# A change to a kernel

A Trainium2 kernel in raw Bass. Each change is traced through the code before it is run; then its result is given, and at the end why.

## The inputs

From the reference program:

~~~python
D_MODEL = 1024
BATCH = 1
SEQ = 1024
DEPTH = 2
DEC_BATCH = 8
DEC_SEQ = 16
PAST_LEN = 256
CHUNK = 64
META = 16
N_HEADS = 16
HEAD_DIM = 64
N_KV_A = 2
WINDOW = 128
WIN_CHUNKS = WINDOW // CHUNK
N_KV_B = 1
N_IDX_HEADS = 8
IDX_DIM = 64
TOPK_MAX = 256
Q_BLOCK = 128
D_FF = 2816
CONV_W = 3
NUM_BUCKETS = 32
MAX_DISTANCE = 128
EPS = 1e-6
N_A = (DEPTH + 1) // 2
N_B = DEPTH // 2
QKV_A = (N_HEADS + 2 * N_KV_A) * HEAD_DIM
QKV_B = (N_HEADS + 2 * N_KV_B) * HEAD_DIM
IN_B = QKV_B + N_IDX_HEADS * IDX_DIM + IDX_DIM + N_IDX_HEADS
SPLIT_B = (N_HEADS * HEAD_DIM, (N_HEADS + N_KV_B) * HEAD_DIM, QKV_B,
           QKV_B + N_IDX_HEADS * IDX_DIM, QKV_B + N_IDX_HEADS * IDX_DIM + IDX_DIM)
kernel_name = "hybrid_swa_sink_dsa_convffn_stream_step"
_drawn_inputs = setup_inputs
def setup_inputs(seed: int = 0) -> dict:
    key = jax.random.key(seed)
    ks = jax.random.split(key, 32)
    f32 = jnp.float32
    nbuf = min(WINDOW, PAST_LEN)
    def nrm(k, shape, scale=1.0):
        return jax.random.normal(k, shape, f32) * scale
    return {
        "x_prompt": nrm(ks[0], (BATCH, SEQ, D_MODEL)),
        "x_sample": nrm(ks[1], (DEC_BATCH, DEC_SEQ, D_MODEL)),
        "cache_meta_k_a": nrm(ks[2], (N_A, DEC_BATCH, META, N_KV_A, HEAD_DIM)),
        "cache_meta_v_a": nrm(ks[3], (N_A, DEC_BATCH, META, N_KV_A, HEAD_DIM)),
        "cache_win_k_a": nrm(ks[4], (N_A, DEC_BATCH, nbuf, N_KV_A, HEAD_DIM)),
        "cache_win_v_a": nrm(ks[5], (N_A, DEC_BATCH, nbuf, N_KV_A, HEAD_DIM)),
        "cache_meta_k_b": nrm(ks[6], (N_B, DEC_BATCH, META, N_KV_B, HEAD_DIM)),
        "cache_meta_v_b": nrm(ks[7], (N_B, DEC_BATCH, META, N_KV_B, HEAD_DIM)),
        "cache_k_b": nrm(ks[8], (N_B, DEC_BATCH, PAST_LEN, N_KV_B, HEAD_DIM)),
        "cache_v_b": nrm(ks[9], (N_B, DEC_BATCH, PAST_LEN, N_KV_B, HEAD_DIM)),
        "cache_kidx_b": nrm(ks[10], (N_B, DEC_BATCH, PAST_LEN, IDX_DIM)),
        "state_conv": nrm(ks[11], (DEPTH, DEC_BATCH, CONV_W - 1, D_FF)),
        "meta_tokens": nrm(ks[12], (META, D_MODEL)),
        "rpe_table": nrm(ks[13], (NUM_BUCKETS, N_HEADS), 0.5),
        "g_attn": 1.0 + nrm(ks[14], (DEPTH, D_MODEL), 0.01),
        "g_ffn": 1.0 + nrm(ks[15], (DEPTH, D_MODEL), 0.01),
        "g_final": 1.0 + nrm(ks[16], (D_MODEL,), 0.01),
        "w_qkv_a": nrm(ks[17], (N_A, D_MODEL, QKV_A), D_MODEL ** -0.5),
        "sinks_a": nrm(ks[18], (N_A, N_HEADS), 0.5),
        "w_o_a": nrm(ks[19], (N_A, N_HEADS * HEAD_DIM, D_MODEL), (N_HEADS * HEAD_DIM) ** -0.5),
        "w_in_b": nrm(ks[20], (N_B, D_MODEL, IN_B), D_MODEL ** -0.5),
        "w_o_b": nrm(ks[21], (N_B, N_HEADS * HEAD_DIM, D_MODEL), (N_HEADS * HEAD_DIM) ** -0.5),
        "w_gate": nrm(ks[22], (DEPTH, D_MODEL, D_FF), D_MODEL ** -0.5),
        "w_up": nrm(ks[23], (DEPTH, D_MODEL, D_FF), D_MODEL ** -0.5),
        "conv_w": nrm(ks[24], (DEPTH, CONV_W, D_FF), CONV_W ** -0.5),
        "conv_b": nrm(ks[25], (DEPTH, D_FF), 0.01),
        "w_down": nrm(ks[26], (DEPTH, D_FF, D_MODEL), D_FF ** -0.5),
    }
def setup_inputs(seed=0):
    import zlib
    import numpy as np
    out = dict(_drawn_inputs(seed))
    spreads = {}
    factors = {'g_attn': 2.943, 'g_ffn': 2.876, 'g_final': 5.714, 'sinks_a': 7.798, 'conv_b': 3.336}
    for name, (base, spread) in spreads.items():
        noise = np.random.default_rng([zlib.crc32(name.encode()), seed]).standard_normal(out[name].shape)
        drawn = base * np.exp(spread * noise) if base else spread * noise
        out[name] = __import__('jax').numpy.asarray(drawn.astype(out[name].dtype))
    for name, factor in factors.items():
        out[name] = (out[name] * factor).astype(out[name].dtype)
    return out
~~~

## The kernel

This version passes the check below. Parts that the changes do not touch are left out, as marked.

~~~python
from contextlib import ExitStack
import numpy as np
import concourse.bass as bass
from concourse import mybir
F32 = mybir.dt.float32
F32R = mybir.dt.float32r
I32 = mybir.dt.int32
I16 = mybir.dt.int16
U16 = mybir.dt.uint16
BF16 = mybir.dt.bfloat16
ALU = mybir.AluOpType
ACT = mybir.ActivationFunctionType
# ... lines 13 to 33 left out
KT = D_MODEL // P
# ... lines 35 to 37 left out
T = MAIN + SAMPLE + 2
NCH = 3
CH = T // NCH
# ... lines 41 to 79 left out
def build(nc, a, out):
    with ExitStack() as ctx:
# ... lines 82 to 107 left out
        whi = [sb(f"w_hi{i}", [P, KT, P], F32R) for i in range(3)]
# ... lines 109 to 196 left out
        tb = [psum(f"ps_tr{i}", [P, 512]) for i in range(2)]
# ... lines 198 to 203 left out
        tr_out = [sem("tr_out_dve"), sem("tr_out_act")]
        w_raw = [sem("w_raw_in0"), sem("w_raw_in1")]
        w_hi_done = sem("w_hi_done")
        w_split = sem("w_split")
        mm_done = sem("gemm_done")
# ... lines 209 to 237 left out
        C_WOB = C_PB + len(proj_b)
        C_FFB = C_WOB + KT
# ... lines 240 to 251 left out
        def last_job(c):
# ... lines 253 to 262 left out
            if c < C_FFB:
                return J_WOB + c - C_WOB
            return ffn_job(J_FFB, c - C_FFB)
# ... lines 266 to 281 left out
        G_X = 21
        G_LOAD = G_X + 3
        G_KV_A = G_LOAD
        G_END_A = G_KV_A + 4
        def width_b(t):
            return META + P * (t + 1)
        G_CTX_A = G_END_A
        G_KI = G_CTX_A + 6
        G_KIS = G_KI + 2
        G_KV_B = G_KIS + DEC_BATCH
        G_END_B = G_KV_B + 3
        G_CTX_B = G_END_B
        G_FIN = G_CTX_B + 6
# ... lines 295 to 570 left out
        def ffn_dve(dve, l, j0):
# ... lines 572 to 606 left out
            def gate(F, u, j, i):
# ... lines 608 to 634 left out
            gate(F0, 0, j0, None)
            up(F0, 0, j0 + 1, None)
            gate(F0 + 1, 1, j0 + 2, None)
# ... lines 638 to 640 left out
            def take_ctx(gi0):
                for gi in (gi0, gi0 + 1):
# ... lines 643 to 645 left out
                    dve.tensor_copy(x3["ctx_rows"][:, 4 * gi * P:4 * gi * P + n], tb[g % 2][0:18, 0:n]).then_inc(tr_out[g % 2], 1)
            def pair(F, jb, i, ctx):
# ... lines 648 to 659 left out
                gate(F + 1, 1, jb + 10, i)
# ... lines 661 to 703 left out
        def tile_masks(t):
            return SRCH_OPS + 1 + max(n for n, (c, _) in enumerate(MASK_STEPS) if c == t - 2)
# ... lines 706 to 716 left out
        def ix_bank(m, p):
            if m >= MIXED:
                return far[p][:, 512 * (m % 2):512 * (m % 2) + 512]
            return tb[p][:] if m % 2 == 0 else ps[m >= MIX][:, p, :]
        def stream_bank(b):
            return po if b % 2 == 0 else tb[0]
# ... lines 723 to 731 left out
        def _(sp):
# ... lines 733 to 740 left out
            def load_ffn(l, c0):
                gate, up = a["w_gate"][l], a["w_up"][l]
# ... lines 743 to 745 left out
                for c, w, f in ((0, gate, 0), (1, up, 0), (2, gate, 1), (3, up, 1)):
                    one(c0 + c, w_cols(w, f * P, P), c0 + c - 1)
                with sp.Fori(0, FT // 2 - 1) as i:
                    f = 2 * i + 2
                    srcs = [gate[:, bass.ds(f * P, P)], None, None, up[:, bass.ds(f * P, P)],
                            gate[:, bass.ds(f * P + P, P)], up[:, bass.ds(f * P + P, P)]]
# ... lines 752 to 760 left out
            def store_ctx(l, g0):
                sp.wait_ge(tr_out[0], (g0 + 7) // 2)
                sp.wait_ge(tr_out[1], (g0 + 6) // 2)
# ... lines 764 to 796 left out
            sp.wait_ge(tr_out[1], 12)
# ... lines 798 to 824 left out
            sp.wait_ge(tr_out[0], (G_KV_A + 3) // 2 + (G_KV_A + 3) % 2)
            sp.wait_ge(tr_out[1], (G_KV_A + 4) // 2)
# ... lines 827 to 892 left out
            for par in range(2):
                g = G_KI + par
                sp.wait_ge(tr_out[g % 2], g // 2 + 1)
# ... lines 896 to 920 left out
            for g in range(G_KV_B + 1, G_KV_B + 3):
                sp.wait_ge(tr_out[g % 2], g // 2 + 1)
# ... lines 923 to 960 left out
            for c in range(C_WOB + 3, C_FFB):
# ... lines 962 to 966 left out
            load_ffn(1, C_FFB)
# ... lines 968 to 971 left out
            for tt in range(9):
                g = G_FIN + 9 + tt
                sp.wait_ge(tr_out[g % 2], g // 2 + 1)
# ... lines 975 to 980 left out
        def _(pool):
            def split(c, n=P, waits=None):
# ... lines 983 to 985 left out
                pool.tensor_copy(whi[c % 3][:, :, 0:n], raw[c % 2][:, :, 0:n]).then_inc(w_hi_done, 1)
                pool.wait_ge(w_hi_done, c + 1)
                pool.tensor_tensor(wlo[c % 3][:, :, 0:n], raw[c % 2][:, :, 0:n],
                                   whi[c % 3][:, :, 0:n].bitcast(F32), ALU.subtract).then_inc(w_split, 1)
# ... lines 990 to 997 left out
            def split_ffn(c0, m):
# ... lines 999 to 1002 left out
                with pool.Fori(0, FT // 2 - 1) as i:
                    for k in range(6):
# ... lines 1005 to 1011 left out
                        pool.tensor_copy(whi[c % 3][:], raw[c % 2][:]).then_inc(w_hi_done, 1)
                        pool.wait_ge(w_hi_done, c + 1 + 6 * i)
                        pool.nop(nofuse=True)
                        pool.tensor_tensor(wlo[c % 3][:], raw[c % 2][:], whi[c % 3][:].bitcast(F32),
# ... lines 1016 to 1085 left out
                split(c)
            pool.wait_ge(s_srow, 2)
            for par in range(2):
                pool.wait_ge(evac[par], (J_WOA - par + 1) // 2)
            pool.wait_ge(first_in, 48)
            pool.memset(first[0:64, :, CW - P + META + 64:288], BIG).then_inc(ca_done, 1)
            for n in range(NU + LAG + 1):
                if n + 2 < NU and is_stream(n + 2):
                    stage_queries(0, n + 2)
                if n < NU:
                    set_sinks(n)
                if n >= LAG + 1:
                    split_output(0, n - LAG - 1)
            split_ffn(C_FFA, 1)
            def scale_rows(i):
                j = J_PB + i
                pool.wait_ge(evac[j % 2], j // 2 + 1)
                dst = x4["kt2"][:] if i == 5 else q[:, i - 6, :]
                pool.tensor_tensor(dst, dst, R[:], ALU.mult).then_inc(p_scaled, 1)
            def set_masks_b():
                pool.wait_ge(parked, 16)
                pool.wait_ge(sq_done, 24)
                pool.wait_ge(xl_done, 24)
                pool.wait_ge(ix_sum, DEC_BATCH)
                m01 = hreg["m01"]
                pool.memset(m01[:], 0.0).then_inc(masks, 1)
                for c in range(6):
                    pool.memset(hreg["scm"][:, sc_off[c + 2]:sc_off[c + 2] + META], 0.0).then_inc(masks, 1)
                pool.wait_ge(masks, 1)
                pool.memset(m01[0:64, 80:144], BIG).then_inc(masks, 1)
                pool.memset(m01[0:64, 144 + 208:416], BIG).then_inc(masks, 1)
                pool.memset(x4["sbias_b"][:, :, 0:P], 0.0).then_inc(zb, 1)
                pool.memset(hreg["sb_vc"][0:96, :], 0.0).then_inc(sv_zero, 1)
            for i, (kind, c0, n) in enumerate(proj_b):
                if i == 1:
                    add_squares(2)
                split(C_PB + i, n)
                if i == 4:
                    pool.wait_ge(tos_in, 16)
                    pool.wait_ge(wi_in, 16 * IDX_HEADS)
                    pool.tensor_tensor(x3["to_stream"][:], x3["to_stream"][:],
                                       x3["wi_rows"][:].unsqueeze(2).to_broadcast([P, DEC_BATCH, P]), ALU.mult).then_inc(tos_scaled, 1)
                if i - 2 >= 5:
                    scale_rows(i - 2)
                if i == 8:
                    set_masks_b()
            for i in range(len(proj_b) - 2, len(proj_b)):
                split(C_WOB + i - len(proj_b) + 2)
                scale_rows(i)
            split(C_WOB + 2)
            pool.wait_ge(p_scaled, 1 + KT)
            pool.memset(rreg["vbd"][:], 0.0).then_inc(vbd_zero, 1)
            pool.memset(rreg["kbd"][:], 0.0).then_inc(kbd_done, 1)
            pool.memset(rreg["comb_s"][:, :, 272:288], 0.0).then_inc(zb, 1)
            pool.wait_ge(kbd_done, 1)
            pool.wait_ge(zb, 2)
            pool.wait_ge(kb_dup, 16)
            for r in range(2):
                pool.tensor_copy(rreg["kbd"][HD * r:HD * (r + 1), META * r:META * (r + 1)],
                                 x4["kt2"][HD * r:HD * (r + 1), 0:META]).then_inc(kbd_done, 1)
            pool.wait_ge(kbd_done, 3)
            pool.wait_ge(bb_in, 16)
            pool.wait_ge(masks, 9)
            add_masks(0)
            for n in range(NU + LAG + 1):
                if n + 2 < NU and is_stream(n + 2):
                    stage_queries(1, n + 2)
                if n + 1 < NU:
                    add_masks(n + 1)
                if n >= LAG + 1:
                    split_output(1, n - LAG - 1)
            split_ffn(C_FFB, 3)
            for k in (1, 3, 5):
                add_one(4, k)
        @block.tensor
        def _(pe):
# ... lines 1162 to 1167 stand in the diff
                    pe.wait_ge(evac[j % 2], j // 2)
                wh, wl = whi[c % 3], wlo[c % 3]
# ... lines 1170 to 1175 stand in the diff
                                pe.matmul(ps[j % 2][0:n, m, 0:ch], w[:, k, 0:n], x_hi[:, k, x0 + m * ch:x0 + (m + 1) * ch],
                                          start=(k == 0 and w is wh), stop=False)
                    for k in range(KT):
                        pe.wait_ge(xl_done, gate + k + 1)
                        for m in range(NCH):
                            mm = pe.matmul(ps[j % 2][0:n, m, 0:ch], wh[:, k, 0:n], x_lo[:, k, x0 + m * ch:x0 + (m + 1) * ch],
                                           start=False, stop=(k == KT - 1))
                    mm.then_inc(mm_done, 1)
                    return
                for k in range(KT):
                    for w, x in ((wh, x_hi), (wh, x_lo), (wl, x_hi)):
                        for m in range(NCH):
                            mm = pe.matmul(ps[j % 2][0:n, m, 0:ch], w[:, k, 0:n], x[:, k, x0 + m * ch:x0 + (m + 1) * ch],
                                           start=(k == 0 and w is wh and x is x_hi), stop=(k == KT - 1 and w is wl))
                        if between is not None and x is x_lo:
                            between(k)
                mm.then_inc(mm_done, 1)
            def square_sum(m, g):
                pe.wait_ge(acc_done, 7 * (m + 1))
                pe.wait_ge(tr_out[0], (g + 1) // 2)
                pe.wait_ge(tr_out[1], g // 2)
                for i in range(NCH):
                    if i == 2:
                        pe.wait_ge(ss_out, 3 * m + 1)
                    pe.matmul(tb[i % 2][:, 0:CH], mean_w[:], x4["acc"][:, i * CH:(i + 1) * CH],
                              start=True, stop=True).then_inc(ss_done, 1)
            def ffn(c0, j0, m, gu0, g_ctx):
                guh, gul = x3["gu_hi"], x3["gu_lo"]
                x0, ch = X0[m // 2], CHL[m // 2]
                gemm(c0, j0, XH, XL, gate=8 * m, l=m // 2)
                square_sum(m, G_END_A if m == 1 else G_END_B)
                for k in range(1, 4):
                    gemm(c0 + k, j0 + k, XH, XL, l=m // 2)
                def job(c, j, i, n_it):
                    pe.wait_ge(w_split, c + 1 + 6 * i)
                    pe.nop(nofuse=True)
                    pe.wait_ge(evac[j % 2], j // 2 + 6 * i)
                    pe.nop(nofuse=True)
                    wh, wl = whi[c % 3], wlo[c % 3]
                    for k in range(KT):
                        for w, x in ((wh, XH), (wh, XL), (wl, XH)):
                            for m_ in range(NCH):
                                mm = pe.matmul(ps[j % 2][:, m_, 0:ch], w[:, k, :], x[:, k, x0 + m_ * ch:x0 + (m_ + 1) * ch],
                                               start=(k == 0 and w is wh and x is XH), stop=(k == KT - 1 and w is wl))
                    mm.then_inc(mm_done, 1)
                def down(c, j, i, f_done):
                    pe.wait_ge(w_split, c + 2 + 6 * i)
                    pe.nop(nofuse=True)
                    pe.wait_ge(gul_done, f_done + 2 * i)
                    pe.nop(nofuse=True)
                    for m_ in range(KT):
                        pe.wait_ge(evac[(j + m_) % 2], (j + m_) // 2 + 6 * i)
                        pe.nop(nofuse=True)
                        for u in range(2):
                            wh, wl = whi[(c + u) % 3], wlo[(c + u) % 3]
                            for w, x in ((wh, guh), (wh, gul), (wl, guh)):
                                for i_ in range(NCH):
                                    mm = pe.matmul(ps[(j + m_) % 2][:, i_, 0:ch], w[:, m_, :], x[:, u, x0 + i_ * ch:x0 + (i_ + 1) * ch],
                                                   start=(u == 0 and w is wh and x is guh), stop=(u == 1 and w is wl))
                        mm.then_inc(mm_done, 1)
                jb = j0 + 4
                with pe.Fori(0, FT // 2 - 2) as i:
                    job(c0 + 4, jb, i, 0)
                    down(c0 + 5, jb + 1, i, gu0 + 2)
                    job(c0 + 7, jb + 9, i, 0)
                    job(c0 + 8, jb + 10, i, 0)
                    job(c0 + 9, jb + 11, i, 0)
                it = FT // 2 - 2
                c, jl = c0 + 4 + 6 * it, jb + 12 * it
                job(c, jl, 0, 0)
                down(c + 1, jl + 1, 0, gu0 + FT - 2)
                ctx_transposes(m // 2, g_ctx, 0)
                job(c + 3, jl + 9, 0, 0)
                ctx_transposes(m // 2, g_ctx, 2)
                job(c + 4, jl + 10, 0, 0)
                job(c + 5, jl + 11, 0, 0)
                ctx_transposes(m // 2, g_ctx, 4)
                last_down(m // 2, c + 6, jl + 12, gu0 + FT)
            def last_down(l, c, j, f_done):
                x0, ch = X0[l], CHL[l]
                def products(m_, u):
                    wh, wl = whi[(c + u) % 3], wlo[(c + u) % 3]
                    guh, gul = x3["gu_hi"], x3["gu_lo"]
                    for w, x in ((wh, guh), (wh, gul), (wl, guh)):
                        for i_ in range(NCH):
                            mm = pe.matmul(ps[(j + m_) % 2][:, i_, 0:ch], w[:, m_, :], x[:, u, x0 + i_ * ch:x0 + (i_ + 1) * ch],
                                           start=(u == 0 and w is wh and x is guh), stop=(u == 1 and w is wl))
                    return mm
                pe.wait_ge(w_split, c + 1)
                pe.wait_ge(gul_done, f_done - 1)
                for m_ in range(2):
                    pe.wait_ge(evac[(j + m_) % 2], (j + m_) // 2)
                    products(m_, 0)
                pe.wait_ge(w_split, c + 2)
                pe.wait_ge(gul_done, f_done)
                for m_ in range(KT):
                    if m_ >= 2:
                        pe.wait_ge(evac[(j + m_) % 2], (j + m_) // 2)
                        products(m_, 0)
                    products(m_, 1).then_inc(mm_done, 1)
            def ctx_transposes(l, g0, gi0):
                pe.wait_ge(conv_step, 3 * FT * l + 3 * min(4 * gi0 + 8, FT))
                for gi in (gi0, gi0 + 1):
                    tr_free(g0 + gi)
# ... lines 1280 to 1289 stand in the diff
                    if g["first"]:
                        pe.wait_ge(p_exp, 2 * (NU * layer + i) + 2)
                    if j >= 2:
                        pe.wait_ge(p_ev[j % 2], j // 2)
                    x = x_of(layer, i)
                    for k, b in enumerate(g["blocks"]):
                        if b == "rinv" and i >= WIDE:
                            pe.wait_ge(p_wide, wide(layer, i))
                            mm = pe.transpose(tb[j % 2][:, P * k:P * (k + 1)],
                                              inverse(layer, i).rearrange("p r d -> p (r d)"), ident[:])
                        elif b == "rinv":
                            pe.wait_ge(p_rinv, NU * layer + i + 1)
                            for r in range(2):
                                mm = pe.matmul(tb[j % 2][HD * r:HD * (r + 1), P * k:P * (k + 1)],
                                               stat(2, i, r).to_broadcast([P, HD]), ident[:], start=True, stop=True)
                        else:
                            c = meta_col(layer, i) if b == "meta" else xcol(layer, i, *b)
                            mm = pe.transpose(tb[j % 2][:, P * k:P * (k + 1)], x[:, c:c + P], ident[:])
                    mm.then_inc(p_tr, 1)
                def products(g):
                    j, i, u = g["j"], g["u"], UNITS[g["u"]]
                    m = NU * layer + i
                    pe.wait_ge(p_ev[j % 2], j // 2 + 1)
                    if g["first"]:
                        single = layer and i >= SINGLE
                        if m >= 2 or single:
                            pe.wait_ge(p_mul, m if single else m - 1)
                        if i == 0:
                            pe.wait_ge(vbd_in, 96 if layer else 64)
                    bank, slot = out_bank(layer, i), pt_slot(layer, g["v"])
                    for k, b in enumerate(g["blocks"]):
                        p = slot[:, P * k:P * (k + 1)]
                        if b == "rinv":
                            continue
                        if b == "meta" and u["b"] is None:
                            for r in range(2):
                                half = slice(HD * r, HD * (r + 1))
                                mm = pe.matmul(bank[half, 0:P], meta_values(u["pr"] // 4)[:, half], p, start=False, stop=True)
                        elif b == "meta":
                            for h in range(1 if layer else KV_A):
                                c = slice(0, P) if layer else slice(HD * h, HD * (h + 1))
                                mm = pe.matmul(bank[:, c], meta_values(h), p[:, c], start=True, stop=True)
                        elif u["b"] is None:
                            r, tile = b
                            mm = pe.matmul(bank[HD * r:HD * (r + 1), 0:P], values(u, tile), p,
                                           start=(tile == key_tiles(layer, u["t"])[0]), stop=False)
                        elif layer:
                            r, tile = b
                            if tile == 0 and r == 0:
                                pe.wait_ge(vb_in, 48 * (u["b"] + 1))
                            mm = pe.matmul(bank[HD * r:HD * (r + 1), 0:P], values(u, tile), p, start=(tile == 0), stop=(tile == 2))
                    if not layer and u["b"] is not None and u["b"] >= 0:
                        r, s2 = g["blocks"][0][0], u["b"] % 2
                        if r == 0:
                            pe.wait_ge(sv_in[s2], 48 * (u["b"] // 2 + 1))
                        for h in range(KV_A):
                            c = slice(HD * h, HD * (h + 1))
                            pe.matmul(bank[HD * r:HD * (r + 1), c], x12["sa_v"][:, s2, c], slot[:, HD * h:HD * (h + 1)],
                                      start=True, stop=False)
                            mm = pe.matmul(bank[HD * r:HD * (r + 1), c], x12["sa_vc"][:, s2, c],
                                           slot[:, P + HD * h:P + HD * (h + 1)], start=False, stop=True)
                    mm.then_inc(p_pv, 1)
                for n in range(NU + LAG):
                    if n == 2:
                        lead()
                    if n < NU:
                        scores(n)
                    gs = AT[layer][n]
                    if gs and gs[0]["keys"] is not None:
                        keys(gs[0])
                        gs = gs[1:]
                    for k in range(0, len(gs), 2):
                        for g in gs[k:k + 2]:
                            transposes(g)
                        for g in gs[k:k + 2]:
                            if g["v"] - 2 >= V0[layer]:
                                products(BY_V[g["v"] - 2])
                for v in range(V_END[layer] - 2, V_END[layer]):
                    products(BY_V[v])
            pe.wait_ge(ident_in, 16)
            pe.wait_ge(gains_in, 48)
            for k in range(KT):
                mm = pe.transpose(tb[0][:, k * 5:(k + 1) * 5], x3["grow"][:, k * P:(k + 1) * P], ident[0:5, 0:5])
            mm.then_inc(pe_tr, 1)
            for g in range(1, G_X):
                tt, kk = divmod(g - 1, 2)
                if kk == 0:
                    pe.wait_ge(x_in[tt], 16)
                tr_free(g)
                for i in range(4):
                    k = 4 * kk + i
                    if tt < 9:
                        mm = pe.transpose(tb[g % 2][:, i * P:(i + 1) * P], x12["x_in"][:, tt, k * P:(k + 1) * P], ident[:])
                    else:
                        mm = pe.transpose(tb[g % 2][:, i * META:(i + 1) * META], x12["m_in"][:, k * P:(k + 1) * P], ident[0:META, 0:META])
                mm.then_inc(pe_tr, 1)
            def constants():
                pe.wait_ge(const_in, 16 * N_CONST)
                for l in range(2):
                    g = G_X + l
                    tr_free(g)
                    for f in range(FT):
                        mm = pe.transpose(tb[g % 2][:, f * 20:(f + 1) * 20], x3["crow"][:, l, f * P:(f + 1) * P], ident[0:20, 0:20])
                    mm.then_inc(pe_tr, 1)
                g = G_X + 2
# ... lines 1395 to 1401 stand in the diff
                gemm(i, J_PA + i, XH, XL, n, gate=0 if i == 0 else None, between=squares_between if i == 1 else None)
                if i == 1:
                    pe.wait_ge(ss_out, 3)
                    constants()
            pe.wait_ge(kdup, 32)
            j = J_PA + 1
            pe.wait_ge(evac[j % 2], j // 2 + 1)
            for gi in range(2):
                g = G_KV_A + gi
                tr_free(g)
                for i in range(4):
                    mm = pe.transpose(tb[g % 2][:, i * P:(i + 1) * P], x4["vf"][:, cols(4 * gi + i)], ident[:])
                mm.then_inc(pe_tr, 1)
            g = G_KV_A + 2
            tr_free(g)
            pe.transpose(tb[g % 2][:, 0:P], x4["vf"][:, 0:P], ident[:])
            pe.transpose(tb[g % 2][:, P:2 * P], x4["vf"][:, MAIN:MAIN + SAMPLE], ident[:]).then_inc(pe_tr, 1)
            g = G_KV_A + 3
            tr_free(g)
            for i, c in enumerate((cols(QT - 1), slice(MAIN, MAIN + SAMPLE), slice(0, P))):
                for kv in range(KV_A):
                    mm = pe.transpose(tb[g % 2][:, i * P + kv * HD:i * P + (kv + 1) * HD], kt_a(kv)[64:128, c], ident[64:128, 64:128])
            mm.then_inc(pe_tr, 1)
            def keys_a(g):
                j, b = g["j"], UNITS[g["keys"]]["b"]
                pe.wait_ge(sa_in[b % 2], 48 * (b // 2 + 1))
                if j >= 2:
                    pe.wait_ge(p_ev[j % 2], j // 2)
                for kv in range(KV_A):
                    d = slice(HD * kv, HD * (kv + 1))
                    for src, rows, c in ((x12["sa_k"], P, 0), (x12["sa_kc"], 32, P)):
                        for p in range(2):
                            mm = pe.matmul(tb[j % 2][HD * p:HD * (p + 1), 160 * kv + c:160 * kv + c + rows],
                                           src[0:rows, b % 2, d], ident[0:rows, 0:rows], start=True, stop=True)
                mm.then_inc(p_tr, 1)
            def scores_a(i):
                u, o = UNITS[i], 512 * (i % 2)
                if i >= 2:
                    pe.wait_ge(p_red, FREE[0][i][i % 2])
                if u["b"] is not None:
                    stream_scores_a(i, u["b"], o)
                    return
                t, pr = u["t"], u["pr"]
                kt = kt_a(pr // 4)
                nw = BAND if t else P
                lhs = [q[HD * r:HD * (r + 1), pr, cols(t)] for r in range(2)]
                keys = [kt[HD * r:HD * (r + 1), :] for r in range(2)]
                c0 = META + P * max(t - 1, 0)
                for r, o_w in ((0, o), (1, o + META)):
                    pe.matmul(far[r][:, o_w:o_w + nw], lhs[r], keys[r][:, c0:c0 + nw], start=True, stop=True)
                for r, o_m in ((0, o + nw), (1, o)):
                    mm = pe.matmul(far[r][:, o_m:o_m + META], lhs[r], keys[r][:, 0:META], start=True, stop=True)
                mm.then_inc(p_sc, 1)
            def stream_scores_a(i, b, o):
                pe.wait_ge(p_q, b + 2)
                if b >= 0:
                    j = KEY_GROUP[0][i]["j"]
                    pe.wait_ge(p_ev[j % 2], j // 2 + 1)
                for p in range(2):
                    r = slice(HD * p, HD * (p + 1))
                    for g in range(KV_A):
                        c = slice(HD * g, HD * (g + 1))
                        k = x4["kts_a"][r, g, :] if b >= 0 else kt_a(g)[r, 0:META]
                        mm = pe.matmul(far[p][c, o:o + unit_width(0, i)], x12["qs_a"][r, c], k, start=True, stop=True)
                mm.then_inc(p_sc, 1)
            pe.wait_ge(kdup, 32)
            for par in range(2):
                pe.wait_ge(evac[par], (J_WOA - par + 1) // 2)
            pe.wait_ge(tr_out[0], (G_END_A + 1) // 2)
            pe.wait_ge(tr_out[1], G_END_A // 2)
            def lead_a():
                pe.wait_ge(w_split, C_WOA + 1)
                keep_busy(C_WOA % 3, po, 20)
            prompt(0, lead_a, scores_a, keys_a, lambda u, tile: x12["vtok"][:, tile, HD * (u["pr"] // 4):HD * (u["pr"] // 4 + 1)],
                   lambda g: rreg["vbd"][:, g, :])
# ... lines 1477 to 1481 left out
            gemm(C_PB, J_PB, XH, XL, HD + IDX_HEADS, gate=16)
# ... lines 1483 to 1486 left out
            for par in range(2):
                g = G_KI + par
                tr_free(g)
                for i, tt in enumerate((range(0, 5), range(5, 9))[par]):
                    c = cols(tt) if tt < 8 else slice(MAIN, MAIN + SAMPLE)
                    mm = pe.transpose(tb[g % 2][:, 72 * i:72 * (i + 1)], x4["kit"][0:72, c], ident[0:72, 0:72])
                mm.then_inc(pe_tr, 1)
            def cached(b):
                g = G_KIS + b
                pe.wait_ge(ki_in[b], 32)
                tr_free(g)
                for i in range(2):
                    mm = pe.transpose(tb[g % 2][:, P * i:P * (i + 1)], ki_cached(b)[:, i, :], ident[:])
# ... lines 1500 to 1510 left out
            def mixed(j):
                m0, m1 = ((0, MIX), (MIX, MIXED))[j - J_MIX]
                def some(k):
                    if k == 0:
                        pe.wait_ge(evac[(j - 1) % 2], (j - 1) // 2 + 1)
                        if j == J_MIX:
                            pe.wait_ge(ki_dup, 16)
                            for g in (G_KIS + DEC_BATCH - 2, G_KIS + DEC_BATCH - 1):
                                pe.wait_ge(tr_out[g % 2], g // 2 + 1)
# ... lines 1520 to 1529 left out
            def stream_products(b):
                if b >= 2:
                    pe.wait_ge(ix_srelu, b - 1)
                bank = stream_bank(b)
                for p in range(2):
                    r = slice(64 * p, 64 * p + 64)
                    lhs = x3["qis"][r, b, :, :].rearrange("p h t -> p (h t)")
                    pe.matmul(bank[r, 0:PAST], lhs, x3["kit_s"][r, b, :], start=True, stop=True)
                    mm = pe.matmul(bank[r, PAST:PAST + DEC_SEQ], lhs, (x4["kit2"] if p else x4["kit"])[r, scols(b)],
# ... lines 1539 to 1559 left out
            for gi in range(3):
# ... lines 1561 to 1563 left out
                tr_free(g)
                if gi:
                    pe.wait_ge(tr_out[(g - 1) % 2], (g - 1) // 2 + 1)
                for i in range(4 if gi < 2 else 2):
                    tt = 4 * gi + i
                    c = cols(tt) if tt < 8 else slice(MAIN, MAIN + SAMPLE) if tt == 8 else slice(0, P)
                    mm = pe.transpose(tb[1][:, P * i:P * (i + 1)], x4["kt2"][:, c], ident[:])
# ... lines 1571 to 1573 left out
            def keys_b(g):
# ... lines 1575 to 1577 left out
                for src, rows, c in ((hreg["sb_k"][:, 0, :], P, 0), (hreg["sb_k"][:, 1, :], P, P), (hreg["sb_kc"][:], META, PAST)):
                    for p in range(2):
                        mm = pe.matmul(tb[j % 2][HD * p:HD * (p + 1), c:c + rows], src, ident[0:rows, 0:rows], start=True, stop=True)
                mm.then_inc(p_tr, 1)
            def stream_scores_b(i, b, o):
                pe.wait_ge(p_q, DEC_BATCH + 1 + b + 2)
                if b >= 0:
                    j = KEY_GROUP[1][i]["j"]
                    pe.wait_ge(p_ev[j % 2], j // 2 + 1)
                for p in range(2):
                    r = slice(HD * p, HD * (p + 1))
                    lhs, x = hreg["qs_b"][r, :], far[p]
                    if b < 0:
                        mm = pe.matmul(x[:, o:o + META], lhs, x4["kt2"][r, 0:META], start=True, stop=True)
                        continue
                    pe.matmul(x[:, o:o + PAST], lhs, hreg["kts_b"][r, 0:PAST], start=True, stop=True)
                    pe.matmul(x[:, o + PAST:o + PAST + DEC_SEQ], lhs, x4["kt2"][r, scols(b)], start=True, stop=True)
                    mm = pe.matmul(x[:, o + 272:o + 288], lhs, hreg["kts_b"][r, PAST:PAST + META], start=True, stop=True)
                mm.then_inc(p_sc, 1)
            def scores_b(i):
                u, free = UNITS[i], FREE[1][i]
                if u["b"] is not None:
                    pe.wait_ge(p_red, free[i % 2])
                    stream_scores_b(i, u["b"], 512 * (i % 2))
                    return
                t, pr = u["t"], u["pr"]
                F, o = far_keys(t), near_at(i)
                lhs = [q[HD * r:HD * (r + 1), pr, cols(t)] for r in range(2)]
                keys = [x4["kt2"][HD * r:HD * (r + 1), :] for r in range(2)]
                nw = BAND if t else P
                f0 = 512 * (i % 2) if t < 3 else 0
                def far_part(c, e):
                    for r in range(2):
                        mm = pe.matmul(far[r][:, f0 + c:f0 + e], lhs[r], keys[r][:, META + c:META + e], start=True, stop=True)
                    return mm
                if t < 3:
                    if i >= 2:
                        pe.wait_ge(p_red, free[i % 2])
                    if F:
                        far_part(0, F)
                else:
                    pe.wait_ge(p_red, free[0])
                    mm = far_part(0, min(F, 512))
                    if t < 6:
                        mm.then_inc(p_sc, 1)
                    pe.wait_ge(p_red, free[1])
                    if F > 512:
                        far_part(512, F)
                for r in range(2):
                    o_w = o + META * (r == 1 and t < 7)
                    mm = pe.matmul(far[r][:, o_w:o_w + nw], lhs[r], keys[r][:, META + F:META + F + nw], start=True, stop=True)
                if t < 7:
                    for r, o_m in ((0, o + nw), (1, o)):
                        mm = pe.matmul(far[r][:, o_m:o_m + META], lhs[r], keys[r][:, 0:META], start=True, stop=True)
                else:
                    if u["n"] == 56:
                        pe.wait_ge(p_mul, NU + SINGLE)
                        pe.wait_ge(kbd_done, 3)
                    else:
                        pe.wait_ge(p_red, free["m"])
                    mm = pe.matmul(near[:, 0:2 * META], q[:, pr, cols(t)], rreg["kbd"][:], start=True, stop=True)
                mm.then_inc(p_sc, 1)
            pe.wait_ge(kb_dup, 16)
            pe.wait_ge(p_scaled, 1 + KT)
            for par in range(2):
                pe.wait_ge(evac[par], (J_WOB - par + 1) // 2)
            pe.wait_ge(tr_out[0], (G_END_B + 1) // 2)
            pe.wait_ge(tr_out[1], G_END_B // 2)
            def lead_b():
                pe.wait_ge(w_split, C_WOB + 1)
                pe.wait_ge(cand_new, CAND["low"] + S2 - 2)
                keep_busy(C_WOB % 3, po, 30)
            prompt(1, lead_b, scores_b, keys_b,
                   lambda u, tile: hreg["kvtok"][:, tile, HD:] if u["b"] is None else (hreg["sb_v"][:, tile, :] if tile < 2 else hreg["sb_vc"][:]),
                   lambda g: rreg["vbd"][:, 0, :])
            pe.wait_ge(pad_done, 2)
            pe.wait_ge(p_out, 2 * NU)
# ... lines 1655 to 1660 stand in the diff
                g = G_FIN + gi
                kk, tt = divmod(gi, 9)
                c = cols(tt) if tt < 8 else slice(MAIN, MAIN + SAMPLE)
                tr_free(g)
                for i in range(4):
                    mm = pe.transpose(tb[g % 2][:, P * i:P * (i + 1)], h[:, 4 * kk + i, c], ident[:])
                mm.then_inc(pe_tr, 1)
            for gi in range(3):
                turn_final(gi)
            pe.wait_ge(acc_done, 7 * 4 + 6)
            pe.wait_ge(sq_done, 8 * 5)
            for tt in range(9):
                c = cols(tt) if tt < 8 else slice(MAIN, MAIN + SAMPLE)
                pe.matmul(far[0][:, tt:tt + 1], x4["acc"][:, c], mean_w[:, 0:1], start=True, stop=False)
                mm = pe.matmul(far[0][:, tt:tt + 1], x4["sq0"][:, c], mean_w[:, 0:1], start=False, stop=True)
            mm.then_inc(mm_done, 1)
            for gi in range(3, 18):
                turn_final(gi)
        def take_rows(eng, copy, g):
            eng.wait_ge(pe_tr, g + 1)
            bank = tb[g % 2]
            if g == 0:
                src, dst = bank[:, 0:40].rearrange("p (k n) -> p k n", k=KT), gT[:]
            elif g < G_X:
                tt, kk = divmod(g - 1, 2)
                if tt < 9:
                    c = cols(tt) if tt < 8 else slice(MAIN, MAIN + SAMPLE)
                    src, dst = bank[:, :].rearrange("p (k n) -> p k n", k=4), h[:, 4 * kk:4 * kk + 4, c]
                else:
                    src = bank[:, 0:4 * META].rearrange("p (k n) -> p k n", k=4)
                    dst = h[:, 4 * kk:4 * kk + 4, 0:META]
            elif g < G_X + 2:
                src, dst = bank[:, 0:20 * FT].rearrange("p (f n) -> p f n", f=FT), convT[:, g - G_X]
            else:
                src, dst = bank[0:HEADS, 0:FLEN], x4["brow"][:]
            copy(dst, src).then_inc(tr_out[g % 2], 1)
        def take_pair_probs(eng, copy, layer, g):
            j, bank, w = g["j"], tb[g["j"] % 2], g["w"]
            eng.wait_ge(p_tr, j + 1)
            if g["keys"] is not None:
                b = UNITS[g["keys"]]["b"]
                if b >= 1:
                    eng.wait_ge(p_sc, SC[layer][STREAM_AT[b - 1]][1])
                dst = hreg["kts_b"][:] if layer else x4["kts_a"][:].rearrange("p g n -> p (g n)")
                copy(dst, bank[:, 0:w]).then_inc(p_ev[j % 2], 1)
                return
            v = g["v"]
            if v - 4 >= V0[layer]:
                eng.wait_ge(p_pv, v - 3)
                old = BY_V[v - 4]
                if old["last"]:
                    eng.wait_ge(p_mul, NU * layer + old["u"] + 1)
            copy(pt_slot(layer, v)[:, 0:w], bank[:, 0:w]).then_inc(p_ev[j % 2], 1)
        def take_kv_a(eng, copy, g):
            eng.wait_ge(pe_tr, g + 1)
            i = g - G_KV_A
            bank = tb[g % 2]
            if i < 2:
                ins = copy(x12["vtok"][:, 4 * i:4 * i + 4, :], bank[:, :].rearrange("p (k n) -> p k n", k=4))
            elif i == 2:
                copy(x12["vmeta"][:], bank[0:META, 0:P])
                ins = copy(rreg["vsam"][:], bank[:, P:2 * P])
            else:
                copy(x12["ktok"][:, 0:2, :], bank[:, 0:2 * P].rearrange("p (k n) -> p k n", k=2))
                ins = copy(x12["ktok"][0:META, 2, :], bank[0:META, 2 * P:3 * P])
            ins.then_inc(tr_out[g % 2], 1)
        @block.scalar
        def _(act):
            def copy(dst, src, scale=1.0):
                return act.activation(dst, src, ACT.Copy, scale=scale)
            def norm(m, j_prev):
                if m == 1:
                    act.wait_ge(stores, 16 * 22)
                def high_part(k):
                    copy(XH[:, k, :], h[:, k, :], gT[:, k, NORM_G[m]:NORM_G[m] + 1]).then_inc(xh_done, 1)
# ... lines 1736 to 1748 left out
                for i in range(NCH if m < 4 else 0):
                    act.wait_ge(ss_done, 3 * m + i + 1)
                    act.activation(R[:, i * CH:(i + 1) * CH], tb[i % 2][:, 0:CH], ACT.Sqrt, bias=eps[:, 0:1]).then_inc(ss_out, 1)
# ... lines 1752 to 1779 left out
            for g in range(1, G_X, 2):
                take_rows(act, copy, g)
            act.wait_ge(tr_out[0], (G_X + 1) // 2)
            act.wait_ge(tr_out[1], G_X // 2)
            act.wait_ge(dve_setup, 3)
            norm(0, 0)
            for g in range(G_X, G_LOAD):
                take_rows(act, copy, g)
            act.wait_ge(mm_done, J_WOA)
            for g in range(G_KV_A, G_END_A):
# ... lines 1790 to 1796 left out
            def take_cached(b):
                g = G_KIS + b
                act.wait_ge(pe_tr, g + 1)
                copy(x3["kit_s"][:, b, :], tb[g % 2][:, 0:PAST]).then_inc(tr_out[g % 2], 1)
# ... lines 1801 to 1835 left out
            def take_kv_b(g):
# ... lines 1837 to 1839 left out
                copy(hreg["kvtok"][:, k:k + m, :], tb[1][:, 0:P * m].rearrange("p (k n) -> p k n", k=m)).then_inc(tr_out[g % 2], 1)
# ... lines 1841 to 1858 left out
            for tt in range(9):
                g = G_FIN + tt
                act.wait_ge(tr_out[g % 2], g // 2 + 1)
# ... lines 1862 to 1864 left out
        def _(dve):
# ... lines 1866 to 1878 left out
            def scale(m):
                for i in range(NCH):
                    dve.wait_ge(ss_out, 3 * m + i + 1)
                    r = R[:, i * CH:(i + 1) * CH]
# ... lines 1883 to 1947 left out
            for g in range(0, G_X, 2):
# ... lines 1949 to 1957 left out
            for i, (kind, c0, _) in enumerate(proj_a):
# ... lines 1959 to 1973 left out
            for g in range(G_KV_A, G_END_A):
# ... lines 1975 to 2017 left out
            def take_qi(i):
# ... lines 2019 to 2023 left out
                o = MAIN - 2 * CH
# ... lines 2025 to 2029 left out
            for par in range(2):
# ... lines 2031 to 2033 left out
                src = tb[g % 2][:, 0:72 * n].rearrange("p (k c) -> p k c", k=n)
                dve.tensor_copy(kitok[:, 5 * par:5 * par + n, 0:HD], src[:, :, 0:HD])
                dve.tensor_scalar(kitok[:, 5 * par:5 * par + n, HD:], src[:, :, HD:], wi_scale, None, ALU.mult).then_inc(tr_out[g % 2], 1)
# ... lines 2037 to 2049 left out
            for g in (G_KI, G_KI + 1):
                dve.wait_ge(tr_out[g % 2], g // 2 + 1)
# ... lines 2052 to 2064 left out
            kk, above, bits_made = tb[0][:, 0:7], tb[0][:, 8:15], F(21)
# ... lines 2066 to 2173 left out
            def reduce_far_b(i, r):
                t = UNITS[i]["t"]
                F = far_keys(t)
# ... lines 2177 to 2222 left out
            for gi in range(18):
                g = G_FIN + gi
# ... lines 2225 to 2231 left out
                if kk == 0:
                    dve.tensor_tensor(y, tb[g % 2][:], gain, ALU.mult).then_inc(tr_out[g % 2], 1)
                else:
                    dve.scalar_tensor_tensor(y, tb[g % 2][:], rs_f[:, tt:tt + 1], gain, ALU.mult, ALU.mult).then_inc(tr_out[g % 2], 1)
# ... lines 2236 to 2259 left out
~~~

## The check

Each version is built for the chip and then run in the instruction-level simulator with its race detector on. The run must end, and the outputs must be finite and agree with the reference within bounds. A version can fail by a data race, a semaphore race, a deadlock, NaN or inf, wrong values, a read of memory that it has not written, or a refusal by the build. The simulator fills memory that was never written with NaN and refuses most reads of bytes that still belong to an earlier tile.

## Change 1, to the kernel above

~~~diff
--- before.py
+++ after.py
@@ -1162,6 +1162,10 @@
             def tr_free(g):
                 if g >= 2:
                     pe.wait_ge(tr_out[g % 2], g // 2)
+            def keep_busy(slot, bank, times):
+                x = whi[slot][:].rearrange("p k n -> p (k n)")
+                for _ in range(times):
+                    pe.matmul(bank[:, 0:CH], whi[slot][:, 0, :], x[:, 0:CH], start=True, stop=True)
             def gemm(c, j, x_hi, x_lo, n=P, gate=None, between=None, l=0):
                 pe.wait_ge(w_split, c + 1)
                 if j >= 2:
@@ -1170,6 +1174,9 @@
                 x0, ch = X0[l], CHL[l]
                 if gate is not None:
                     for k in range(KT):
+                        if k == KT - 1 and gate in (KT, 3 * KT):
+                            pe.wait_ge(tr_out[0], ((G_END_A if l == 0 else G_END_B) + 1) // 2)
+                            keep_busy(c % 3, tb[0], 12)
                         pe.wait_ge(xh_done, gate + k + 1)
                         for w in (wh, wl):
                             for m in range(NCH):
@@ -1280,10 +1287,6 @@
                     for f in range(4 * gi, min(4 * gi + 4, FT)):
                         mm = pe.transpose(tb[(g0 + gi) % 2][0:18, (f - 4 * gi) * P:(f - 4 * gi + 1) * P], cs[:, f, :], ident[:])
                     mm.then_inc(pe_tr, 1)
-            def keep_busy(slot, bank, times):
-                x = whi[slot][:].rearrange("p k n -> p (k n)")
-                for _ in range(times):
-                    pe.matmul(bank[:, 0:CH], whi[slot][:, 0, :], x[:, 0:CH], start=True, stop=True)
             def prompt(layer, lead, scores, keys, values, meta_values):
                 def transposes(g):
                     j, i = g["j"], g["u"]
@@ -1395,7 +1398,9 @@
                 tr_free(g)
                 pe.matmul(tb[g % 2][0:HEADS, 0:FLEN], x3["tab"][:], x3["bsel"][:], start=True, stop=True).then_inc(pe_tr, 1)
             def squares_between(k):
-                if k == 6:
+                if k == KT - 1:
+                    pe.wait_ge(tr_out[0], (G_X + 1) // 2)
+                    keep_busy(1, tb[0], 12)
                     square_sum(0, G_X)
             pe.wait_ge(dve_setup, 1)
             for i, (kind, _, n) in enumerate(proj_a):
@@ -1655,6 +1660,8 @@
             for m_ in range(KT):
                 gemm(C_WOB + m_, J_WOB + m_, OH, XL, l=1)
             ffn(C_FFB, J_FFB, 3, FT, G_CTX_B)
+            tr_free(G_FIN)
+            keep_busy((C_FFB + 65) % 3, tb[G_FIN % 2], 8)
             for par in range(2):
                 pe.wait_ge(evac[par], (J_FIN - par + 1) // 2)
             def turn_final(gi):
~~~

### Trace

1. Hunks in order.
 - (a) `keep_busy` moves up in the PE body, text unchanged.
 - (b) `gemm` at k = 7 with gate 8 or 24 waits on `tr_out[0]`, then issues 12 matmuls from `whi[c % 3]` into `tb[0]`.
 - (c) The old definition goes.
 - (d) `squares_between` fires at k = 7 instead of 6, waits on `tr_out[0]` and runs 12 matmuls from `whi[1]` into `tb[0]` before `square_sum`.
 - (e) After the last `ffn`, `tr_free(G_FIN)` is followed by 8 matmuls from `whi[(C_FFB + 65) % 3]` into `tb[G_FIN % 2]`.

2. Names and operands. `keep_busy` is still local to the PE function and defined before `gemm` and `lead_a`. MAIN comes to 16 + 1024 = 1040, T = 1040 + 128 + 2 = 1170 and CH = 390. The moving operand is columns 0:390 of a 1024-column view, stationary is 128 by 128, and output is 390 fp32 = 1560 bytes, inside one 2 KiB bank. Both operands are F32R in SBUF, output is PSUM. Legal for TensorE.

3. Group numbers: G_X = 21, G_LOAD = G_KV_A = 24, G_END_A = G_CTX_A = 28, G_KI = 34, G_KIS = 36, G_KV_B = 44, G_END_B = G_CTX_B = 47, G_FIN = 53.

4. Hunk (d): is `whi[1]` written over all columns that are read? Columns 0:390 cover k = 0..2 and six columns of k = 3, so a narrow split would leave holes. Job 1 is evacuated into `x4["vf"]`, whose transposes use all 128 partitions, so n = 128; the `proj_a` list itself is left out. `gemm(1)` has passed `pe.wait_ge(w_split, c + 1)`, value 2, so both halves of chunk 1 exist. The next writer of slot 1 is chunk 4; the extra reads precede job 1's `mm_done` on the PE queue. The split's own release wait is left out.

5. Hunk (d): is `tb[0]` free? Wait value is (21 + 1)//2 = 11; even groups 0, 2, ..., 20 are eleven. Groups from 21 on are issued only after `gemm(1)`, 21 to 23 by `constants()`, so 11 is both reachable and exact. Afterwards `square_sum(0, 21)` repeats the wait and overwrites with `start=True`; per the Trainium skill's tensor page, matmuls start and complete in program order. ACT reads only after `ss_done`, which the filler does not increment.

6. Could delaying `square_sum` to k = 7 lock anything? It needs `acc_done` 7 and, at i = 2, `ss_out` 1, which follows its own first `ss_done`. Neither needs `gemm(1)`'s `mm_done`. `between(k)` is still called once at k = 7, after the `x_lo` products. The `ps` accumulation continues with `wl` in other banks, so the `start=True` into `tb[0]` clears no bits of it.

7. Hunk (b): which calls enter? Gates are 0, 8 (m = 1), 16 (`C_PB`) and 24 (m = 3). `C_PB`, whose n is 72, is excluded by `(KT, 3 * KT)`. The two FFN chunks are full width by `one(c0 + c, w_cols(w, f * P, P), ...)`, and `w_split` is waited for.

8. At m = 1 the wait is 29//2 = 14: even groups 0..26 are fourteen. At m = 3 it is 48//2 = 24: even groups 0..46 are twenty-four. Both were already waited for before `prompt`, so neither blocks.

9. Does `tr_out` cover attention's use of `tb[0]`? It does not; those copies count in `p_ev`. `products` runs `pe.wait_ge(p_ev[j % 2], j // 2 + 1)` for every v up to `V_END`, and the stream scores wait likewise for key groups. PE has therefore seen every attention evacuation before the output GEMMs. The missing `acc_done` wait protects `x4["acc"]`, which the filler does not read.

10. DVE also keeps `kk` and `above` in `tb[0]` for the search. Attention B writes that bank repeatedly before m = 3, so any ordering needed must come earlier than the filler. The DVE lines are left out.

11. Hunk (e): bank is `tb[1]`. `tr_free(53)` waits for `tr_out[1]` at 26; odd groups 1..51 are twenty-six, the last a context group of FFN B, already issued. Group 53 is then transposed by PE with the same wait, and DVE waits for its `pe_tr`. In the FFN, it = 9, c = c0 + 58 and `last_down` starts at c0 + 64, so chunk 65 is the last and its `w_split` was waited for. No later split exists.

12. Remaining doubt: (e) reads `whi` after the final `mm_done` of the FFN. A tail buffer sharing those bytes would race, but `whi` is its own `sb` allocation and no printed line reuses it.

13. Forecast: a pass. The riskiest new access is the filler into `tb[0]` after attention, closed by the `p_ev` wait at the head of `products`; the late `whi` read is the residual risk.

Verdict before the run: it passes the check (chance of passing: 88 in 100).

### Result

The version passed the check.

## Why change 1 passed

A near version failed with a data race:

~~~text
RaceCondition: Single-core race (core 0)
READ(w_hi0) without proper synchronization with prior op WRITE(w_hi0) which is Pool instruction #12, but this READ is only synchronized with Pool instructions through #9.
Prior Instruction I-753 :  PL TensorCopy wait:S[gemm_done]>=1 out=[dt.float32r@w_hi0_set:[[1024, 128], [1, 1024]]] in=[dt.float32@w_raw1_set:[[1024, 128], [1, 1024]]]  update:S[w_hi_done]++1
[cut]
~~~

From that version to this one:

~~~diff
--- before.py
+++ after.py
@@ -1401,5 +1401,5 @@
                 if k == KT - 1:
                     pe.wait_ge(tr_out[0], (G_X + 1) // 2)
-                    keep_busy(0, tb[0], 12)
+                    keep_busy(1, tb[0], 12)
                     square_sum(0, G_X)
             pe.wait_ge(dve_setup, 1)
@@ -1662,5 +1662,5 @@
             ffn(C_FFB, J_FFB, 3, FT, G_CTX_B)
             tr_free(G_FIN)
-            keep_busy(0, tb[G_FIN % 2], 8)
+            keep_busy((C_FFB + 65) % 3, tb[G_FIN % 2], 8)
             for par in range(2):
                 pe.wait_ge(evac[par], (J_FIN - par + 1) // 2)
~~~

The easiest place to break is the filler inside `gemm(1)`, because it reads a weight slot directly. `pe.wait_ge(w_split, c + 1)` gives value 2 there, so chunks 0 and 1 are split and nothing later is promised. Pool writes `whi[c % 3]`: slot 1 holds chunk 1, and its next writer is chunk 4.

The line that keeps this right is `keep_busy(1, tb[0], 12)`. It reads the slot that `gemm(1)` itself uses, ahead of that job's `mm.then_inc(mm_done, 1)`.

The near version read slot 0 at the same point. Job 0 had already raised `gemm_done` to 1. The message shows a Pool TensorCopy waiting for `gemm_done` >= 1, taking `w_raw1` and writing `w_hi0`; 3 % 2 = 1 and 3 % 3 = 0, so this is chunk 3. The READ was synchronized only through Pool #9, while the write is #12. The message does not name the reading instruction; it is likely the slot 0 filler in `gemm(1)`.

By the same pattern chunk 4 likely waits for `gemm_done` >= 2, which follows the filler, but `split`'s wait lines are left out. The deciding rule comes from the code and the message: a slot that a later split will rewrite may be read before the increment that releases it, or after a wait on `w_split` for that split; hunk (e) reads after its job's increment and is safe because no later split exists.

On a chip. No chip run of this version is shown, and a pass in the simulator leaves that open.

The trace in hindsight. The forecast was right. Step 4 decided it: chunk 1 present by `w_split` 2, next writer chunk 4, the extra reads ahead of job 1's `mm_done`. 

Recounted: `tr_out[0]` 11, 14 and 24, and `tr_out[1]` 26, all match the group counts; the last chunk is c0 + 65.

Step 13 ranks the `tb[0]` access after attention as riskiest, while the near run shows the weight slot of step 4 to be the sharper risk.

Left-out lines or inference carry MAIN in step 2, the width and release wait in step 4, the DVE search in step 10, the DVE wait in step 11 and the allocation in step 12. The pass settles these doubts for the simulator only.

To carry over. When filler matmuls are added inside a job of a rotating weight buffer, check that they read that job's own slot and are issued before the job's completion increment, because an earlier job's slot is already released for overwriting.
